# A change to a kernel

A Trainium2 kernel in raw Bass. Each change is traced through the code before it is run; then its result is given, and at the end why.

## The inputs

From the reference program:

~~~python
D_MODEL = 1024
BATCH = 1
SEQ = 512
DEPTH = 1
CONV_WIDTH = D_MODEL
CONV_KERNEL = 31
N_RET_HEADS = 8
RET_QK_DIM = D_MODEL // N_RET_HEADS
RET_V_DIM = 2 * RET_QK_DIM
RET_QK_WIDTH = N_RET_HEADS * RET_QK_DIM
RET_V_WIDTH = N_RET_HEADS * RET_V_DIM
RET_CHUNK = 128
ROPE_BASE = 10000.0
D_FF = 2816
FFN_CONV_KERNEL = 3
LN_EPS = 1e-5
DEEPNORM_ALPHA = (2.0 * DEPTH) ** 0.25
DEEPNORM_BETA = (8.0 * DEPTH) ** -0.25
N_MOD = 6
IN_SIZES = (RET_QK_WIDTH, RET_QK_WIDTH, RET_V_WIDTH, RET_V_WIDTH,
            CONV_WIDTH, CONV_WIDTH, D_MODEL, D_MODEL)
IN_WIDTH = sum(IN_SIZES)
IN_SPLITS = tuple(int(s) for s in np.cumsum(IN_SIZES)[:-1])
_first_inputs = first_inputs
_narrow_inputs = first_inputs
GRID_W = 64
CTX_LEN = 256
D_MIX = D_MODEL
HG_WIDTH = D_MIX // 2
HG_HEAD_DIM = 128
HG_HEADS = HG_WIDTH // HG_HEAD_DIM
ML_WIDTH = D_MIX - HG_WIDTH
ML_HEADS = 4
ML_V_DIM = ML_WIDTH // ML_HEADS
ML_QK_DIM = ML_V_DIM // 2
ML_QK_WIDTH = ML_HEADS * ML_QK_DIM
CONV_K = 3
def setup_inputs(seed=0):
    out = dict(first_inputs(seed))
    for name, value in second_inputs(seed + 1).items():
        if name != "x":
            out[name + "_2"] = value
    for name, value in third_inputs(seed + 2).items():
        if name != "x":
            out[name + "_3"] = value
    return out
def setup_inputs(seed=0):
    import zlib
    import numpy as np
    out = dict(_drawn_inputs(seed))
    spreads = {}
    factors = {'norm1_w_2': 3.003,
     'ml_conv_w_2': 7.916,
     'ml_conv_b_2': 115.197,
     'ml_norm_w_2': 5.507,
     'meta_tokens_3': 4.549,
     'attn_norm_g_3': 8.0,
     'mla_q_norm_g_3': 8.0,
     'w_uq_3': 3.714,
     'mla_kv_norm_g_3': 8.0,
     'ffn_norm_g_3': 8.0,
     'final_norm_g_3': 27.053}
    for name, (base, spread) in spreads.items():
        noise = np.random.default_rng([zlib.crc32(name.encode()), seed]).standard_normal(out[name].shape)
        drawn = base * np.exp(spread * noise) if base else spread * noise
        out[name] = jnp.asarray(drawn.astype(out[name].dtype))
    for name, factor in factors.items():
        out[name] = (out[name] * factor).astype(out[name].dtype)
    return out
~~~

## The kernel

This version passes the check below. Parts that the changes do not touch are left out, as marked.

~~~python
from contextlib import ExitStack
import numpy as np
import concourse.bass as bass
from concourse import mybir
F32 = mybir.dt.float32
F32R = mybir.dt.float32r
U8 = mybir.dt.uint8
I32 = mybir.dt.int32
ALU = mybir.AluOpType
ACT = mybir.ActivationFunctionType
AX = mybir.AxisListType
P = 128
# ... lines 13 to 48 left out
        self.sem, self.base = handle, 0
# ... lines 50 to 61 left out
class Core:
    def __init__(self, nc, ctx, ap):
# ... lines 64 to 87 left out
        self.sq = sb("sq", [P, 3, 512])
        self.rstd = sb("rstd", [P, 512])
        at = nc.sbuf_base
# ... lines 91 to 93 left out
        self.bank = [ctx.enter_context(nc.psum_tensor(f"bank{i}", [P, 512], F32)) for i in range(8)]
# ... lines 95 to 113 left out
        self.more = [sig(f"more{i}") for i in range(13)]
# ... lines 115 to 123 left out
        at = VEC_AT[name]
# ... lines 125 to 128 left out
        if (at, size) not in self.rounded:
# ... lines 130 to 143 left out
        at = m % PARTED * PIECE
        return self.highs[:, at:at + self.pieces[self.dense_at[m]][1]]
    def low(self, m):
        at = m % PARTED * PIECE
# ... lines 148 to 165 left out
    def make_high(self, act, m):
# ... lines 167 to 172 left out
        act.activation(self.high(m), self.raw(n), ACT.Copy).then_inc(self.high_made.sem, 1)
# ... lines 174 to 195 left out
        total, at = len(tiles) * len(cuts), 0
# ... lines 197 to 278 left out
class Dense(Pass):
    def __init__(self, k, name, src, chunks, per=1, act=None, dve=None, counts=None, ready=None, first=None):
        self.k, self.src, self.chunks, self.per = k, src, chunks, per
        self.tiles = k.plan[name]
        self.act_evict, self.dve_evict, self.counts, self.ready = act, dve, counts or {}, ready
# ... lines 284 to 318 left out
    def tensor_step(self, pe, i):
        k, cols = self.k, self.cols
        for n in range(self.per * i, self.per * (i + 1)):
# ... lines 322 to 325 left out
            for m, a, b in self.tiles[n]:
                pe.wait_ge(k.low_made.sem, m + 1)
                high, low = k.high(m), k.low(m)
                for c in range(len(self.chunks)):
                    out = self.bank(n, c)
                    for kk in range(a, b):
                        if n == 0 and c == 0 and self.ready:
                            self.ready(pe, kk - start)
# ... lines 334 to 360 left out
    def __init__(self, k, name, src, rows, act, row=None, **rest):
# ... lines 362 to 418 left out
class Norm(Pass):
    def __init__(self, k, src, whole, nt, n, mean, eps, center, gain=None, post=None, shift=None, parts=None,
                 after=None):
        self.k, self.src, self.whole, self.nt, self.n, self.center = k, src, whole, nt, n, center
        self.gain, self.post, self.shift, self.parts, self.after = gain, post, shift, parts, after
# ... lines 424 to 454 left out
    def squares(self, act):
        k = self.k
        for j in range(self.nt):
            if self.center:
                act.wait_ge(*k.dve_done(j + 1))
            elif self.after:
# ... lines 461 to 527 left out
    def ready(self, eng, j):
        if self.parts:
            eng.wait_ge(*self.k.parted(j + 1 - self.nt))
        elif self.shifts:
# ... lines 532 to 534 left out
class Halves(Pass):
    def __init__(self, k, src, parts, nt):
        self.k, self.src, self.parts, self.nt = k, src, parts, nt
        self.counts = {k.act_done: nt, k.parted: nt}
    def scalar(self, act):
        for j in range(self.nt):
            act.activation(self.parts(j)[0], self.src(j), ACT.Copy).then_inc(self.k.act_done.sem, 1)
# ... lines 542 to 566 left out
class Start(Pass):
# ... lines 568 to 582 left out
        for n, at in enumerate(B1_ROW):
            sp.dma_start(k.arena[0:1, at:at + 1024], ap["b_v"][:, 1024 * n:1024 * (n + 1)]).then_inc(k.loaded.sem, 16)
        sp.dma_start(k.arena[:, B1_QK:B1_QK + 2048].bitcast(I32), ap["masks"]).then_inc(k.masks_in.sem, 16)
    def scalar(self, act):
# ... lines 587 to 591 left out
        act.activation(k.ones_r[:, :], k.mean[0:1, 3, :], ACT.Copy).then_inc(k.constants.sem, 1)
# ... lines 593 to 635 left out
def conv_input(k, src, ready):
# ... lines 637 to 649 left out
    return Dense(k, "w_cpair", src, LAT_ONLY, 2, act_evict, dve_evict, None, ready, first=zeros)
# ... lines 651 to 670 left out
def to_tiles(k, name, src, chunks, func, dst, bias=None, ready=None):
    def act_evict(act, i, d):
        d.done(act, i)
        for c in range(len(chunks)):
            act.activation(dst(i, c), d.bank(i, c), func, **({"bias": k.v(bias, i)} if bias else {})
                           ).then_inc(*d.free(i, c))
    return Dense(k, name, src, chunks, 1, act_evict, ready=ready)
class RowParts(Pass):
    def __init__(self, k, staged):
        self.k, self.staged, self.counts = k, staged, {k.act_done: 2}
    def scalar(self, act):
        k = self.k
        self.staged.evicted(act, 2 * (DT - 1))
        for n, at in enumerate(B1_ROW):
            act.activation(k.stage_r[0:1, 1024 * n:1024 * (n + 1)], k.arena[0:1, at:at + 1024], ACT.Copy
# ... lines 686 to 688 left out
        for n, at in enumerate(B1_ROW):
# ... lines 690 to 692 left out
def conv_out(k, parts, ready):
# ... lines 694 to 696 left out
    return Dense(k, "w_conv_out", lambda kk, c: parts(kk), LAT_ONLY, 1, None, dve_evict, None, ready)
def head_values(k, h):
    return k.a(B1_V + 1024 * h, 4, 256)
def values(k, parts):
    def act_evict(act, i, d):
        d.done(act, i)
        dst = k.arena[:, B1_V + 2048 * i:B1_V + 2048 * (i + 1)].rearrange("p (h t e) -> p h t e", h=2, t=4)
        for t in range(4):
            act.activation(dst[:, :, t, :], d.bank(i, t).rearrange("p (h e) -> p h e", e=256), ACT.Copy
                           ).then_inc(*d.free(i, t))
    def row(i):
        at = B1_ROW[i // 2]
# ... lines 709 to 753 left out
def stage_retention(k):
# ... lines 755 to 760 left out
    at = [0, 512, 896, 1152]
    scale = float(P ** -0.5)
    rotated, scored, summed, mean_in, variance_in = k.more[0:5]
    roped, weighted, centred, normed, inverted = k.more[5:10]
    copied, squared, tabled = k.more[10:13]
    B = k.bank
    where = [(2, 0), (3, 0), (4, 0), (3, 384)]
    with k.nc.Block() as block:
# ... lines 769 to 776 left out
        def _(pe):
# ... lines 778 to 782 left out
            for h in range(RET_HEADS + 1):
                if h < RET_HEADS:
# ... lines 785 to 787 left out
                    for j in range(4):
                        bank, col = where[j]
                        pe.matmul(B[bank][:, col:col + 512 - j * P], qk[:, 2 * h + 1, j * P:(j + 1) * P],
                                  qk[:, 2 * h, j * P:], start=True, stop=True).then_inc(scored.sem, 1)
# ... lines 792 to 800 left out
                if h < RET_HEADS:
# ... lines 802 to 806 left out
                    mm.then_inc(summed.sem, 1)
# ... lines 808 to 814 left out
        def _(act):
            for h in range(RET_HEADS + 1):
# ... lines 817 to 823 left out
                if h < RET_HEADS:
                    act.wait_ge(*summed(h + 1))
                    for e in range(2):
                        act.activation(qk[:, 2 * h + e, :], B[6 + e][:, :], ACT.Copy).then_inc(copied.sem, 1)
# ... lines 828 to 835 left out
        def _(dve):
# ... lines 837 to 849 left out
            for h in range(RET_HEADS + 1):
                if h < RET_HEADS:
                    if h:
                        dve.wait_ge(*summed(h))
                    dve.wait_ge(*tabled(16 * (h + 1)))
                    for j in range(4):
                        bank, col = where[j]
                        dve.wait_ge(*scored(4 * h + (j + 1 if j != 1 else 4)))
# ... lines 858 to 879 left out
    for s, m in ((k.act_done, n), (rotated, n), (scored, 4 * n), (summed, n), (mean_in, n), (variance_in, n),
# ... lines 881 to 907 left out
def retention_gate(k, src):
    r, low, high = k.a(B1_QK, 16, 512), k.r(B1_QK, 16, 512), k.r(B1_V, 16, 512)
    gates = k.stage[:, :, :, :].rearrange("p a b c -> p (a b) c")
    def highs(act, i):
        act.wait_ge(*k.dve_done(i + 1))
        act.activation(high[:, i, :], r[:, i, :], ACT.Copy).then_inc(k.act_done.sem, 1)
# ... lines 914 to 933 left out
def retention_out(k):
# ... lines 935 to 937 left out
    def act_evict(act, i, d):
        act.wait_ge(*k.dve_done(i + 1))
        act.activation(high[:, i, :], k.X[:, i, :], ACT.Copy).then_inc(k.act_done.sem, 1)
# ... lines 941 to 954 left out
def residual(k, name, src, chunks, gate, alpha=1.0, ready=None, reloaded=False, x=None):
# ... lines 956 to 958 left out
    def act_evict(act, i, d):
        if i == 0:
            if reloaded:
                act.wait_ge(*k.loaded(0))
            for n in range(DT):
                act.activation(tile(n, 0), tile(n, 0), ACT.Copy, scale=alpha).then_inc(k.act_done.sem, 1)
# ... lines 965 to 971 left out
    return Dense(k, name, src, chunks, 1, act_evict if alpha != 1.0 else None, dve_evict,
                 {k.act_done: DT} if alpha != 1.0 else None, ready)
# ... lines 974 to 980 left out
def conv_up(k, src, parts, ready):
# ... lines 982 to 985 left out
    def act_evict(act, i, d):
# ... lines 987 to 995 left out
        act.activation(parts(i)[0], y[:, i % 2, 0, :512], ACT.Copy).then_inc(k.act_done.sem, 1)
# ... lines 997 to 1015 left out
    return Dense(k, "w_up", src, LAT_ONLY, 2, act_evict, dve_evict,
                 {k.act_done: 4 * FT, k.dve_done: 3 * FT, k.parted: FT}, ready)
def swiglu(k, name, src, chunks, parts, n, ready):
    widths = [b - a for a, b in chunks]
    at = [sum(widths[:c]) for c in range(len(chunks))]
# ... lines 1021 to 1026 left out
    def act_evict(act, i, d):
# ... lines 1028 to 1034 left out
        act.activation(parts(i)[0], whole(i)[:, :total], ACT.Copy).then_inc(k.act_done.sem, 1)
# ... lines 1036 to 1045 left out
    return Dense(k, name, src, chunks, 2, act_evict, dve_evict, {k.act_done: n, k.parted: n}, ready)
# ... lines 1047 to 1056 left out
def block_one(k):
# ... lines 1058 to 1078 left out
    padded = conv_input(k, h_src, first.ready)
# ... lines 1080 to 1083 left out
              RowParts(k, padded)]
    conv_norm = Norm(k, lambda j: conv_tile(k, j), lambda j: conv_tile(k, j), DT, SEQ, 0, LN_EPS, True,
                     lambda j: k.v("cln_g", j), ACT.Silu, lambda j: k.v("cln_b", j), conv_parts, conv_done)
    passes += [conv_norm, conv_out(k, conv_parts, conv_norm.ready), values(k, h)]
    run(k, passes)
    stage_rope_tables(k)
    stage_retention(k)
    gated, mixed_in = retention_gate(k, h_src), retention_out(k)
    mixed = residual(k, "w_out", h_src, LAT_ONLY, lambda n, c: k.mod1[:, 16 + n:17 + n], ALPHA,
                     parted_before(k, DT), True)
    ln1 = Norm(k, lambda j: k.X[:, j, :], lambda j: k.X[:, j, :], DT, SEQ, 0, LN_EPS, True, lambda j: k.v("ln1_g", j),
               None, lambda j: k.v("ln1_b", j), None, mixed.evicted)
    centred = k.a(B1_HIDDEN, DT, SEQ)
    second = Norm(k, lambda j: k.X[:, j, :], lambda j: centred[:, j, :], DT, SEQ, 0, LN_EPS, True,
                  lambda j: k.gain[:, 1, j:j + 1], None, lambda j: k.mod1[:, 24 + j:25 + j], h, ln1.ready)
    hidden = terms(k, B1_HIDDEN, B1_HIDDEN + FT * SEQ, FT, SEQ)
    up = conv_up(k, h_src, hidden, second.ready)
    down = residual(k, "w_down", lambda kk, c: hidden(kk), LAT_ONLY, lambda n, c: k.mod1[:, 40 + n:41 + n], ALPHA,
                    parted_before(k, FT))
    ln2 = Norm(k, lambda j: k.X[:, j, :], lambda j: k.X[:, j, :], DT, SEQ, 0, LN_EPS, True, lambda j: k.v("ln2_g", j),
               None, lambda j: k.v("ln2_b", j), None, down.evicted)
    return [Vectors(k), gated, LaterGains(k), mixed_in, Reload(k), mixed, ln1, second, up, down, LoadContext(k), ln2]
HEADS2 = 4
CH = 2 * 64
NCH = TOK // CH
B2_HIGH = A_S
B2_LOW = B2_HIGH + DT * TOK
B2_WHOLE = B2_LOW + DT * TOK
B2_WHOLE_CTX = B2_WHOLE + DT * SEQ
B2_HIDDEN = B2_WHOLE
B2_OUT = B2_WHOLE
B2_QG = B2_OUT + 512
B2_F = B2_QG + 8 * 512
B2_V = B2_F + 8 * TOK
B2_WORK = B2_V + 2 * NCH * 512
ML_QP = B2_OUT + 5 * 512
ML_KC = ML_QP + 4 * 660
ML_Q = ML_KC + 2 * 258
ML_K = ML_Q + 2 * 512
ML_O = ML_K + 2 * TOK
ML_RAW = B2_V
ML_OUT = B2_WORK
B3_HIGH = A_S
B3_LOW = B3_HIGH + DT * (META + SEQ)
LAST_HIDDEN = A_S + 8192
BOTH = [(0, CTX), (CTX, TOK)]
class SecondGains(Pass):
    def __init__(self, k):
        self.k, self.counts = k, {k.gained: 2}
    def vector(self, dve):
        k = self.k
        dve.wait_ge(k.mod_done.sem, len(k.mod_at))
        m = k.mod2[:, :, :].rearrange("p t w -> p (t w)")
        dve.tensor_tensor(m, m, k.v("b_mod", 0, 144), ALU.add).then_inc(k.gained.sem, 1)
        dve.wait_ge(*k.gained(1))
        for at, w in ((0, 0), (1, 1), (2, 0), (3, 1), (4, 0)):
            dve.scalar_tensor_tensor(k.gain[:, at, :], k.mod2[:, 24 * (at // 2) + 8:24 * (at // 2) + 16, w], 1.0,
                                     k.v(f"norm{at // 2 + 1}", 0, 8), ALU.add, ALU.mult)
        for at, m, w in ((5, 16, 1), (6, 16, 0), (7, 64, 0)):
            ins = dve.tensor_scalar(k.gain[:, at, :], k.mod2[:, m:m + 8, w], 0.5, None, ALU.mult)
        ins.then_inc(k.gained.sem, 1)
        dve.wait_ge(*k.gained(2))
def values_two(k, src):
    val = k.arena[:, B2_V:B2_V + 2 * NCH * 512].rearrange("p (s t e) -> p s t e", s=2, t=NCH)
    def act_evict(act, i, d):
        d.done(act, i)
        for t in range(NCH):
            act.activation(val[:, i, t, :], d.bank(i, t), ACT.Copy).then_inc(*d.free(i, t))
    return TokenDense(k, "w_v2", src, [P] * NCH, act_evict)
def stage_hgrn(k):
    qg = k.a(B2_QG, 8, 512)
    fpre = k.a(B2_F, 8, TOK)
    val = k.arena[:, B2_V:B2_V + 2 * NCH * 512].rearrange("p (s t e) -> p s t e", s=2, t=NCH)
    out = k.a(B2_OUT, 4, 512)
    pres = [k.arena[:, A_XC + n * TOK:A_XC + (n + 1) * TOK] for n in range(2)]
    keys = [k.arena[:, B2_WORK + n * TOK:B2_WORK + (n + 1) * TOK] for n in range(2)]
    suf = k.arena[:, B2_WORK + 2 * TOK:B2_WORK + 3 * TOK]
    both = [k.arena[:, A_XC + 2 * TOK:A_XC + 2 * TOK + 512], k.arena[:, B2_WORK + 3 * TOK:B2_WORK + 3 * TOK + 512]]
    decayed = k.rstd
    score = k.sq
# ... lines 1164 to 1170 stand in the diff
    levels = 7
    with k.nc.Block() as block:
        @block.vector
        def _(dve):
            for d in range(2):
                dve.memset(score[:, d, :], 0.0)
            dve.tensor_tensor(k.v("lb1", 0, 8), k.v("lb0", 0, 8), k.v("lb1", 0, 8), ALU.subtract
                              ).then_inc(k.dve_done.sem, 1)
            dve.wait_ge(*k.act_done(1))
            dve.tensor_scalar(k.v("lb1", 0, 8), k.v("lb0", 0, 8), -1.0, 1.0, ALU.mult, ALU.add)
        @block.scalar
        def _(act):
            act.wait_ge(*k.dve_done(1))
            act.activation(k.v("lb0", 0, 8), k.v("lb1", 0, 8), ACT.Sigmoid).then_inc(k.act_done.sem, 1)
    k.dve_done.counted(1)
    k.act_done.counted(1)
    links = []
    with k.nc.Block() as block:
        @block.scalar
        def _(act):
            def gates(n):
# ... lines 1192 to 1203 stand in the diff
        @block.tensor
# ... lines 1205 to 1211 stand in the diff
                    t = slice((c - 2) * CH, (c - 1) * CH)
                    pe.matmul(B[4][:, t], val[:, 0, c, h * P:(h + 1) * P], score[:, d, t], start=True, stop=False)
                    mm = pe.matmul(B[4][:, t], state[:, i, :], decayed[:, t], start=False, stop=True)
                mm.then_inc(summed.sem, 1)
            for n, (h, d) in enumerate(units):
# ... lines 1217 to 1224 stand in the diff
                        qx = qg[:, h, t] if lev == 0 else both[lev % 2][:, t]
                        mm = pe.matmul(B[lev % 4][:, t], kx, qx, start=True, stop=True)
                    mm.then_inc(scored.sem, 1)
                    if n and lev == 1:
                        sums(n - 1)
                pe.wait_ge(*ready(9 * n + 9))
                if n:
                    pe.wait_ge(*taken(n))
                for c in range(NCH):
                    mm = pe.transpose(B[4 + c // 4][:, (c % 4) * P:(c % 4 + 1) * P], key[:, c * CH:(c + 1) * CH],
                                      k.ident[:, :])
                mm.then_inc(turned.sem, 1)
                pe.wait_ge(*turn_copied(n + 1))
                for c in range(NCH):
                    mm = pe.matmul(B[6 + c // 4][:, (c % 4) * P:(c % 4 + 1) * P], key_t[:, c, :],
                                   val[:, 0, c, h * P:(h + 1) * P], start=True, stop=True)
                mm.then_inc(kv_done.sem, 1)
            sums(len(units) - 1)
        @block.vector
        def _(dve):
            d_ = k.dve_done
            def link(ins):
                links.append(1)
                ins.then_inc(d_.sem, 1)
                dve.wait_ge(*d_(len(links)))
            def merge(n, lev):
                h, d = units[n]
                dve.wait_ge(*scored(8 * n + lev + 1))
                dve.copy_predicated(score[:, d, :].rearrange("p (c t) -> p c t", t=CH),
                                    k.masks[:, 8 * d + lev:8 * d + lev + 1, :].to_broadcast([P, 4, CH]),
                                    B[lev % 4][:, :].rearrange("p (c t) -> p c t", t=CH)).then_inc(merged.sem, 1)
# ... lines 1256 to 1262 stand in the diff
                    kv = B[6 + c // 4][:, (c % 4) * P:(c % 4 + 1) * P]
                    at = c * CH + (CH - 1 if d == 0 else 0)
                    if i == 1:
                        link(dve.tensor_copy(state[:, i, :], kv))
                    else:
                        link(dve.scalar_tensor_tensor(state[:, i, :], state[:, i - 1, :], pre[:, at:at + 1], kv,
                                                      ALU.mult, ALU.add))
                dve.sem_inc(states.sem, 1)
            def take(n):
                h, d = units[n]
                dve.wait_ge(*summed(n + 1))
                if d == 0:
                    link(dve.tensor_scalar(out[:, h, :], B[4][:, :], float(P ** -0.5), None, ALU.mult))
                else:
                    link(dve.scalar_tensor_tensor(out[:, h, :], B[4][:, :], float(P ** -0.5), out[:, h, :],
                                                  ALU.mult, ALU.add))
                dve.sem_inc(taken.sem, 1)
            for n, (h, d) in enumerate(units):
                pre, key = pres[n % 2], keys[n % 2]
                one = k.v("lb1", 4 * d + h)
                dve.wait_ge(*gated(n + 1))
                dve.tensor_scalar(pre, pre, one, k.v("lb0", 4 * d + h), ALU.mult, ALU.add)
                dve.memset(suf, 1.0)
                link(dve.tensor_scalar(key, key, one, None, ALU.mult))
                dve.sem_inc(ready.sem, 1)
                qh, kh = 1 - d, d
                for lev in range(1, levels + 1):
                    m = 1 << (lev - 1)
                    edge = m - 1 if d == 0 else 0
                    def halves(ap):
                        return ap.rearrange("p (b s m) -> p b s m", s=2, m=m)
                    x = halves(both[lev % 2])
                    q4, p4, s4, k4 = halves(qg[:, h, :]), halves(pre), halves(suf), halves(key)
                    nctx = CTX // (2 * m)
                    if lev > 2:
                        dve.wait_ge(*scored(8 * n + lev - 1))
                    elif n:
                        dve.wait_ge(*scored(8 * n))
                    nb = TOK // (2 * m)
                    at = len(links)
                    links.extend([1, 1, 1])
                    dve.tensor_tensor(x[:, :, kh, :], k4[:, nctx:, kh, :], s4[:, nctx:, kh, :], ALU.mult
                                      ).then_inc(d_.sem, 1)
                    dve.tensor_tensor(x[:, :, qh, :], q4[:, :, qh, :], p4[:, nctx:, qh, :], ALU.mult
                                      ).then_inc(ready.sem, 1)
                    dve.wait_ge(*d_(at + 1))
# ... lines 1309 to 1315 stand in the diff
                    dve.tensor_tensor(p4[:, :, qh, :], p4[:, :, qh, :],
                                      p4[:, :, kh, edge:edge + 1].to_broadcast([P, nb, m]), ALU.mult
                                      ).then_inc(d_.sem, 1)
                    dve.wait_ge(*d_(at + 3))
# ... lines 1320 to 1325 stand in the diff
                dve.tensor_tensor(decayed[:, :], qg[:, h, :], pre[:, CTX:], ALU.mult)
                link(dve.tensor_tensor(key, key, suf, ALU.mult))
                dve.sem_inc(ready.sem, 1)
# ... lines 1329 to 1335 stand in the diff
    run(k, [Norm(k, lambda j, h=h: out[:, h, :], lambda j, h=h: out[:, h, :], 1, 512, 2, RMS_EPS, False,
                 lambda j, h=h: k.v(weight, h)) for h in range(HEADS2)])
    with k.nc.Block() as block:
        @block.vector
        def _(dve):
            for h in range(HEADS2):
                dve.tensor_tensor(out[:, h, :], out[:, h, :], gates[:, h, :], ALU.mult)
def grid(ap):
    return ap.rearrange("p (r c) -> p r c", c=64)
class Zeros(Pass):
    def __init__(self, k):
        self.k, self.counts = k, {k.dve_done: 1}
    def vector(self, dve):
        dve.memset(self.k.arena[:, ML_QP:ML_Q], 0.0).then_inc(self.k.dve_done.sem, 1)
def memory_inputs(k, lat_src, src):
    pads = k.arena[:, ML_QP:ML_QP + 4 * 660].rearrange("p (t r c) -> p t r c", t=4, c=66)
    kctx = k.a(ML_KC, 2, 258)
    mq, mk = k.a(ML_Q, 2, 512), k.a(ML_K, 2, TOK)
    osig = k.a(ML_O, 4, 512)
    raw = k.a(ML_RAW, 4, TOK)
    def queries(act, i, d):
        act.wait_ge(*k.dve_done(0))
        d.done(act, i)
        act.activation(pads[:, i, 1:9, 1:65], grid(d.bank(i)), ACT.Copy).then_inc(*d.free(i))
    def keys(act, i, d):
        d.done(act, i)
        act.activation(kctx[:, i, 1:257], d.bank(i, 0), ACT.Copy).then_inc(*d.free(i, 0))
        act.activation(pads[:, 2 + i, 1:9, 1:65], grid(d.bank(i, 1)), ACT.Copy).then_inc(*d.free(i, 1))
    def outputs(act, i, d):
        d.done(act, i)
        act.activation(osig[:, i, :], d.bank(i), ACT.Sigmoid).then_inc(*d.free(i))
    def conv(dve):
        outs = [grid(mq[:, 0, :]), grid(mq[:, 1, :]), grid(mk[:, 0, CTX:]), grid(mk[:, 1, CTX:])]
        d = k.dve_done
        for t in range(2):
            of_queries.evicted(dve, t)
            for c in range(2):
                of_keys.evicted(dve, t, c)
        for tap in range(9):
            dy, dx = divmod(tap, 3)
            for t in range(4):
                x = pads[:, t, dy:dy + 8, dx:dx + 64]
                if tap:
                    dve.wait_ge(*d(4 * (tap - 1) + t + 1))
                    dve.scalar_tensor_tensor(outs[t], x, k.v("mconv_w", 9 * t + tap), outs[t], ALU.mult, ALU.add
                                             ).then_inc(d.sem, 1)
                else:
                    dve.tensor_scalar(outs[t], x, k.v("mconv_w", 9 * t), k.v("mconv_b", t), ALU.mult, ALU.add
                                      ).then_inc(d.sem, 1)
        for dx in range(3):
            for t in range(2):
                y, x, w = mk[:, t, :CTX], kctx[:, t, dx:dx + CTX], k.v("mconv_w", 9 * (2 + t) + 3 + dx)
                if dx:
                    dve.wait_ge(*d(36 + 2 * (dx - 1) + t + 1))
                    dve.scalar_tensor_tensor(y, x, w, y, ALU.mult, ALU.add).then_inc(d.sem, 1)
                else:
                    dve.tensor_scalar(y, x, w, k.v("mconv_b", 2 + t), ALU.mult, ALU.add).then_inc(d.sem, 1)
    def gates(act, i, d):
        act.wait_ge(*k.dve_done(0))
        for t in range(2):
            act.activation(mq[:, t, :], mq[:, t, :], ACT.Silu)
            act.activation(mk[:, t, :], mk[:, t, :], ACT.Silu)
        d.done(act, 0)
        for c, (a, b) in enumerate(BOTH):
            for g in range(4):
                ins = act.activation(raw[0:4, g, a:b], d.bank(0, c)[32 * g:32 * g + 4], ACT.Identity,
                                     bias=k.v("ml_gb")[32 * g:32 * g + 4])
            ins.then_inc(*d.free(0, c))
    zeros = Zeros(k)
    of_queries = Dense(k, "w_mq", lat_src, LAT_ONLY, 1, queries)
    of_keys = Dense(k, "w_mk", src, BOTH, 1, keys)
    return [zeros, of_queries, of_keys, Dense(k, "w_mo", lat_src, LAT_ONLY, 1, outputs, None, {k.dve_done: 42},
                                              first=conv), Dense(k, "w_gates", src, BOTH, 1, gates)]
def stage_mlstm(k):
    mq, mk = k.a(ML_Q, 2, 512), k.a(ML_K, 2, TOK)
    raw = k.a(ML_RAW, 4, TOK)
    val = k.arena[:, B2_V:B2_V + 2 * NCH * 512].rearrange("p (s t e) -> p s t e", s=2, t=NCH)
    out = k.a(ML_OUT, 4, 512)
    free = k.arena[:, A_S:A_S + 6 * TOK + 48]
    run = free[:, 0:2 * TOK].rearrange("p (d t) -> p d t", t=TOK)
# ... lines 1416 to 1424 left out
    B = k.bank
# ... lines 1426 to 1489 left out
    units = [(h, d) for h in range(HEADS2) for d in range(2)]
    spread, negated, clipped, weighed, scored, probed, summed, absolute, finished, bounded = k.more[0:10]
# ... lines 1492 to 1496 left out
    with k.nc.Block() as block:
        @block.tensor
        def _(pe):
            def sums(pe, n, h, d, j):
# ... lines 1501 to 1507 left out
                pe.matmul(den[:, lo:hi], k.mean[:, 3, :], prob[:, j % 2, lo:hi],
                          start=j == 0, stop=j == NCH - 1).then_inc(summed.sem, 1)
            for n, (h, d) in enumerate(units):
# ... lines 1511 to 1515 left out
                for j in range(NCH):
# ... lines 1517 to 1519 left out
                    pe.matmul(B[2 + j % 2][:, lo:hi], mk[r, h // 2, j * P:(j + 1) * P], mq[r, h // 2, lo:hi],
                              start=True, stop=True).then_inc(scored.sem, 1)
# ... lines 1522 to 1529 left out
        def _(act):
            def denominator(n):
                act.wait_ge(*summed(6 * (n + 1)))
# ... lines 1533 to 1535 left out
            for n, (h, d) in enumerate(units):
# ... lines 1537 to 1540 left out
                act.activation(negm[:, :], B[0][:, :], ACT.Copy, scale=-1.0).then_inc(negated.sem, 1)
# ... lines 1542 to 1558 left out
            denominator(len(units) - 1)
        @block.vector
        def _(dve):
# ... lines 1562 to 1566 left out
            def finish(n):
                h, d = units[n]
# ... lines 1569 to 1578 left out
            for n, (h, d) in enumerate(units):
                dve.wait_ge(*negated(n + 1))
                for j in range(NCH):
# ... lines 1582 to 1590 left out
                    dve.wait_ge(*scored(6 * n + j + 1))
                    dve.wait_ge(*weighed(6 * n + j + 1))
                    if 6 * n + j >= 2:
                        dve.wait_ge(*summed(6 * n + j - 1))
# ... lines 1595 to 1600 left out
            finish(len(units) - 1)
            steps[:] = chain
    n = len(units)
    for s, m in ((spread, n), (negated, n), (clipped, 4 * n), (weighed, 6 * n), (scored, 6 * n), (probed, 6 * n),
                 (summed, 6 * n), (absolute, n), (finished, n), (bounded, n), (d_, len(steps))):
# ... lines 1606 to 1621 left out
def block_two(k, before):
# ... lines 1623 to 1641 left out
    ready = passes[-1].ready
    for n, (a, b) in enumerate(((0, 11), (11, 22))):
        hidden = terms(k, B2_HIDDEN, B2_HIDDEN + (b - a) * TOK, b - a, TOK)
        passes.append(swiglu(k, ("ffn1_w1", n), src, BOTH, hidden, b - a, None if n else ready))
# ... lines 1646 to 1654 left out
    passes.append(to_tiles(k, "w_qg2", lat_src, LAT_ONLY, ACT.Silu, lambda i, c: qg[:, i, :], ready=passes[-1].ready))
    passes.append(to_tiles(k, "w_f2", src, BOTH, ACT.Copy, lambda i, c: fpre[:, i, slice(*BOTH[c])]))
# ... lines 1657 to 1672 left out
    up = swiglu(k, "ffn2_w1", lambda kk, c: h(kk), LAT_ONLY, hidden, FT, third.ready)
# ... lines 1674 to 1680 left out
QB = 5
# ... lines 1682 to 1685 left out
ROWS = [min(P, T3 - P * b) for b in range(QB)]
# ... lines 1687 to 1704 left out
def values_three(k, src):
    v = k.a(A3_V, QB, 512)
    def act_evict(act, i, d):
        d.done(act, i)
        for t in range(QB):
            act.activation(v[:ROWS[t], t, :], d.bank(i, t), ACT.Copy).then_inc(*d.free(i, t))
    return TokenDense(k, "w_vs", src, ROWS, act_evict)
def stage_rope3(k, tiles, rows, rot, cos, sin):
# ... lines 1713 to 1715 left out
    turned, swapped = k.more[0:2]
    with k.nc.Block() as block:
        @block.tensor
        def _(pe):
            for j, x in enumerate(tiles):
# ... lines 1721 to 1725 left out
                mm.then_inc(turned.sem, 1)
        @block.vector
        def _(dve):
            for j, x in enumerate(tiles):
                t = tmp[:rows, j % 2, :]
                dve.wait_ge(*turned(j + 1))
# ... lines 1732 to 1741 left out
    for s, m in ((turned, n), (swapped, n), (k.dve_done, 2 * n)):
        s.counted(m)
def stage_selection(k):
# ... lines 1745 to 1747 left out
    score = k.arena[:, A3_SC:A3_SC + T3]
# ... lines 1749 to 1751 left out
    weighted, scored, rectified, added = k.more[0:4]
    B = k.bank
    units = [(b, h) for b in range(1, QB) for h in range(8)]
    with k.nc.Block() as block:
        @block.tensor
        def _(pe):
# ... lines 1758 to 1760 left out
            for n, (b, h) in enumerate(units):
# ... lines 1762 to 1767 left out
                mm.then_inc(scored.sem, 1)
        @block.scalar
        def _(act):
            for n, (b, h) in enumerate(units):
                act.wait_ge(*scored(n + 1))
# ... lines 1773 to 1779 left out
        def _(dve):
# ... lines 1781 to 1790 left out
            for n, (b, h) in enumerate(units):
                s = score[:ROWS[b], :WIDTH[b]]
# ... lines 1793 to 1812 left out
    n = len(units)
    for s, m in ((weighted, 1), (scored, n), (rectified, n), (added, n), (k.dve_done, weighted.chain)):
        s.counted(m)
def stage_attention(k, query, keyf, value, bias, scale, first_tile, fetch=None):
# ... lines 1817 to 1820 left out
    scored, biased, exped, normed, turned, moved, summed, kept = k.more[0:8]
    B = k.bank
    units = [(b, h) for b in range(QB) for h in range(HEADS3)]
    N = len(units)
    with k.nc.Block() as block:
# ... lines 1826 to 1830 left out
        def _(pe):
            for i in range(N + 3):
                if i < N:
                    n, (b, h) = i, units[i]
# ... lines 1835 to 1839 left out
                    mm.then_inc(scored.sem, 1)
                if 2 <= i < N + 2:
                    n, (b, h) = i - 2, units[i - 2]
# ... lines 1843 to 1849 left out
                    mm.then_inc(turned.sem, 1)
                if i >= 3:
                    n, (b, h) = i - 3, units[i - 3]
# ... lines 1853 to 1859 left out
                    mm.then_inc(summed.sem, 1)
        @block.scalar
        def _(act):
            for i in range(N + 3):
                if 2 <= i < N + 2:
                    n, (b, h) = i - 2, units[i - 2]
                    act.wait_ge(*turned(n + 1))
                    if n >= 2:
                        act.wait_ge(*summed(n - 1))
                    full = min(b + 1, 4)
                    ins = act.activation(p_t[:, n % 2, :full, :ROWS[b]],
                                         B[4][:, :full * P].rearrange("p (t q) -> p t q", q=P)[:, :, :ROWS[b]], ACT.Copy)
                    if b == 4:
                        ins = act.activation(p_t[:ROWS[4], n % 2, 4, :ROWS[b]], B[5][:ROWS[4], :ROWS[b]], ACT.Copy)
                    ins.then_inc(moved.sem, 1)
                if i < N:
                    n, (b, h) = i, units[i]
# ... lines 1877 to 1880 left out
                if i >= 3:
                    n, (b, h) = i - 3, units[i - 3]
                    act.wait_ge(*summed(n + 1))
                    r = slice(64 * (h % 2), 64 * (h % 2) + 64)
                    act.activation(out[r, first_tile + h // 2, b * P:b * P + ROWS[b]], B[6 + n % 2][r, :ROWS[b]],
                                   ACT.Copy).then_inc(kept.sem, 1)
        @block.vector
        def _(dve):
            d = k.dve_done
            for i in range(N + 1):
                if i < N:
                    n, (b, h) = i, units[i]
                    s = s_buf[:ROWS[b], n % 3, :WIDTH[b]]
                    dve.wait_ge(*scored(n + 1))
                    if n >= 3:
                        dve.wait_ge(*turned(n - 2))
# ... lines 1897 to 1903 left out
                if i >= 1:
                    n, (b, h) = i - 1, units[i - 1]
# ... lines 1906 to 1910 left out
    for s in (scored, biased, exped, normed, turned, moved, summed, kept):
        s.counted(N)
    k.dve_done.counted(2 * N)
def stage_latent_projections(k, tables):
# ... lines 1915 to 1930 left out
    with k.nc.Block() as block:
        @block.tensor
        def _(pe):
            for n, (kind, h, c) in enumerate(outs):
# ... lines 1935 to 1942 left out
                elif kind == "k":
# ... lines 1944 to 1950 left out
        def _(act):
            act.activation(km[64:96, 0, :], misc[64:96, :], ACT.Copy)
            for n, (kind, h, c) in enumerate(outs):
                act.wait_ge(*k.pe_done(n + 1))
                cols = slice(c * half, (c + 1) * half)
                if kind == "q":
                    dst, src = qm[:96, h, cols], k.bank[n % 8][:96, :half]
                elif kind == "k":
                    dst, src = km[:64, h, cols], k.bank[n % 8][:64, :half]
                else:
                    dst, src = v[:ROWS[h], h, :], k.bank[n % 8][:ROWS[h], :]
                act.activation(dst, src, ACT.Copy).then_inc(k.act_done.sem, 1)
# ... lines 1963 to 1966 left out
    with k.nc.Block() as block:
        @block.scalar
        def _(act):
            for h in range(1, HEADS3):
                act.activation(km[64:96, h, :], km[64:96, 0, :], ACT.Copy)
def block_three(k, before):
# ... lines 1973 to 1984 left out
    norm = Norm(k, lambda j: k.X[:, j, :], lambda j: whole[:, j, :], DT, SEQ, 0, RMS_EPS, False,
                lambda j: k.v("attn_norm", j), parts=lambda j: (high[:, j, META:], low[:, j, META:]),
                after=before[-1].ready)
    run(k, before + [norm, to_tiles(k, "w_r3", src, CHUNKS3, ACT.Copy, lambda i, c: r[:, i, slice(*CHUNKS3[c])],
                                    ready=norm.ready),
                     values_three(k, rows_src),
                     to_tiles(k, "w_misc", src, CHUNKS3, ACT.Copy, lambda i, c: misc[:, i, slice(*CHUNKS3[c])])])
# ... lines 1992 to 2035 left out
    up = swiglu(k, "w_gu3", lambda kk, c: h(kk), LAT_ONLY, hidden, FT, middle.ready)
# ... lines 2037 to 2040 left out
class Store(Pass):
    def __init__(self, k, last, out):
        self.k, self.last, self.out = k, last, out
    def sync(self, sp):
        k = self.k
        rows = self.out.rearrange("(k p) t -> p k t", p=P)
        for j in range(DT):
            self.last.ready(sp, j)
# ... lines 2049 to 2069 left out
def _constants():
# ... lines 2071 to 2082 left out
    for lev in range(7):
        m = 1 << lev
# ... lines 2085 to 2121 left out
    at = np.cumsum([0, 1024, 1024, 2048, 2048, 1024, 1024, 1024, 1024])
# ... lines 2123 to 2233 left out
~~~

## The check

Each version is built for the chip and then run in the instruction-level simulator with its race detector on. The run must end, and the outputs must be finite and agree with the reference within bounds. A version can fail by a data race, a semaphore race, a deadlock, NaN or inf, wrong values, a read of memory that it has not written, or a refusal by the build. The simulator fills memory that was never written with NaN and refuses most reads of bytes that still belong to an earlier tile.

## Change 1, to the kernel above

~~~diff
--- before.py
+++ after.py
@@ -1164,7 +1164,7 @@
     spare = k.stage[:, :, :, :].rearrange("p a b c -> p (a b c)")
     key_t = spare[:, 0:TOK].rearrange("p (c d) -> p c d", d=P)
     state = spare[:, TOK:2 * TOK].rearrange("p (c d) -> p c d", d=P)
-    gated, ready, scored, merged, turned, turn_copied, kv_done, states, summed, taken = k.more[0:10]
+    gated, ready, scored, merged, turned, turn_copied, kv_done, states, summed, taken, placed = k.more[0:11]
     B = k.bank
     units = [(h, d) for h in range(HEADS2) for d in range(2)]
     order = [[0, 1, 2, 3, 4, 5], [1, 0, 5, 4, 3, 2]]
@@ -1192,12 +1192,26 @@
                 h, d = units[n]
                 act.activation(pres[n % 2], fpre[:, 2 * h + d, :], ACT.Sigmoid)
                 act.activation(keys[n % 2], fpre[:, 2 * h + d, :], ACT.Sigmoid, scale=-1.0).then_inc(gated.sem, 1)
+            def place(n, lev):
+                h, d = units[n]
+                m = 1 << (lev - 1)
+                act.wait_ge(*scored(8 * n + lev + 1))
+                if lev == levels - 1:
+                    act.wait_ge(*merged(6 * n + 6))
+                for at in range(0, P, 2 * m):
+                    s, t = (at, at + m) if d == 0 else (at + m, at)
+                    dst = score[s:s + m, d, :].rearrange("p (c t) -> p c t", t=CH)
+                    src = B[lev % 4][s:s + m, :].rearrange("p (c t) -> p c t", t=CH)
+                    ins = act.activation(dst[:, :, t:t + m], src[:, :, t:t + m], ACT.Copy)
+                ins.then_inc(placed.sem, 1)
             gates(0)
             for n in range(len(units)):
                 if n + 1 < len(units):
                     if n:
                         act.wait_ge(*taken(n))
                     gates(n + 1)
+                place(n, levels - 1)
+                place(n, levels)
                 act.wait_ge(*turned(n + 1))
                 act.activation(flat(key_t[:, 0:4, :]), B[4][:, :], ACT.Copy)
                 act.activation(flat(key_t[:, 4:6, :]), B[5][:, :256], ACT.Copy).then_inc(turn_copied.sem, 1)
@@ -1205,7 +1219,8 @@
         def _(pe):
             def sums(n):
                 h, d = units[n]
-                pe.wait_ge(*merged(8 * n + 8))
+                pe.wait_ge(*merged(6 * n + 6))
+                pe.wait_ge(*placed(2 * n + 2))
                 pe.wait_ge(*states(n + 1))
                 for i in range(2, NCH):
                     c = order[d][i]
@@ -1217,8 +1232,12 @@
                 key = keys[n % 2]
                 for lev in range(levels + 1):
                     pe.wait_ge(*ready(9 * n + lev + 1))
-                    if 8 * n + lev >= 4:
-                        pe.wait_ge(*merged(8 * n + lev - 3))
+                    if lev >= 4:
+                        pe.wait_ge(*merged(6 * n + lev - 3))
+                    elif n and lev < 2:
+                        pe.wait_ge(*merged(6 * n + lev - 1))
+                    elif n:
+                        pe.wait_ge(*placed(2 * n + lev - 3))
                     for c in range(4):
                         t = slice(c * CH, (c + 1) * CH)
                         kx = key[:, CTX + c * CH:CTX + (c + 1) * CH] if lev == 0 else both[lev % 2][:, t]
@@ -1256,7 +1275,6 @@
             def carry(n):
                 h, d = units[n]
                 pre = pres[n % 2]
-                merge(n, levels)
                 dve.wait_ge(*kv_done(n + 1))
                 for i in range(1, NCH):
                     c = order[d][i - 1]
@@ -1309,7 +1327,7 @@
                     dve.tensor_tensor(s4[:, :, kh, :], s4[:, :, kh, :],
                                       p4[:, :, qh, edge:edge + 1].to_broadcast([P, nb, m]), ALU.mult
                                       ).then_inc(d_.sem, 1)
-                    if lev > 1:
+                    if 1 < lev < levels:
                         merge(n, lev - 1)
                     dve.wait_ge(*ready(9 * n + lev + 1))
                     dve.wait_ge(*d_(at + 2))
@@ -1320,6 +1338,8 @@
                     if lev == 1:
                         if n:
                             carry(n - 1)
+                        if n >= 2:
+                            dve.wait_ge(*placed(2 * n - 2))
                         merge(n, 0)
                     if n and lev == 3:
                         take(n - 1)
@@ -1329,7 +1349,7 @@
             carry(len(units) - 1)
             take(len(units) - 1)
     n = len(units)
-    for s, m in ((gated, n), (ready, 9 * n), (scored, 8 * n), (merged, 8 * n), (turned, n), (turn_copied, n),
+    for s, m in ((gated, n), (ready, 9 * n), (scored, 8 * n), (merged, 6 * n), (placed, 2 * n), (turned, n), (turn_copied, n),
                  (kv_done, n), (states, n), (summed, n), (taken, n), (k.dve_done, len(links))):
         s.counted(m)
 def stage_head_norms(k, out, weight, gates):
~~~

### Trace

1. Hunks in order.
 - The signals: `placed` becomes `k.more[10]`.
 - ScalarE: `place(n, lev)` copies blocks of B[2] (lev 6) and B[3] (lev 7) into `score[:, d]`. It waits on `scored` and `merged` and increments `placed`.
 - TensorE `sums`: waits merged(6n+6) and placed(2n+2).
 - TensorE level loop: new bank-reuse waits.
 - VectorE `carry`: loses `merge(n, levels)`.
 - VectorE level loop: merges only for `1 < lev < levels`.
 - VectorE lev 1: waits placed(2n-2) from n=2 on, before `merge(n, 0)`.
 - Counts: merged 6n, placed 2n.

2. Merge count. `merge(n,0)` runs at lev 1, and `merge(n, lev-1)` for lev 2..6 gives levels 1..5. That is six per unit and 48 over eight units, equal to `(merged, 6 * n)`. `place` increments once per call on its last activation: 2 per unit, 16 in all, equal to `(placed, 2 * n)`.

3. Are the copied blocks the masked ones? `pe.matmul(B[lev % 4][:, t], kx, qx)` puts keys on partitions and queries on columns. VectorE writes keys in half `kh = d` and queries in half `qh = 1 - d`, with m = 1 << (lev-1).
 - d=0, lev 6: m=32, at=0 and 64, partitions 0:32 with columns 32:64, and 64:96 with 96:128 of each of four chunks. That is key half 0, query half 1.
 - d=0, lev 7: m=64, partitions 0:64, columns 64:128.
 - d=1, lev 6: partitions 32:64 with columns 0:32, and 96:128 with 64:96.
 - d=1, lev 7: partitions 64:128, columns 0:64.
 These are the whole cross blocks that each level computes. Diagonal and smaller blocks do not overlap them, so a plain copy leaves the other merges intact. The mask-building lines are left out; the halves in the printed writes define the same blocks.

4. Operand legality. ScalarE reads PSUM and writes SBUF. Start partitions are 0, 32, 64, 96 with lengths 32 or 64, and 64 starts only at 0 or 64. Source and destination both have shape [m, 4, m]. Every byte of B[2] and B[3] is written by the four chunk matmuls before `scored` rises.

5. Bank reuse in TensorE, against the last reader of each bank.
 - Unit 0: lev 0..3 have no wait, and lev 4..7 wait merged(1..4), the merges of lev 0..3.
 - Unit 3: lev 0 waits merged(17), the fifth merge of unit 2 (lev 4, bank 0). Lev 1 waits merged(18), its lev 5, bank 1. Lev 2 waits placed(5), the lev 6 copy of unit 2, bank 2. Lev 3 waits placed(6), its lev 7 copy, bank 3. Lev 4 waits merged(19), lev 0 of unit 3.
 - Unit 7: lev 2 waits placed(13), lev 3 placed(14), lev 7 merged(46), its own lev 3.
 Each matches.

6. Can ScalarE and another engine sit in one bank together? `place(n,6)` reads bank 2 after merged(6n+6), so VectorE has finished `merge(n,2)` there. The next `merge(n+1,2)` needs `scored` from a matmul that waited placed(2n+1). Bank 3 behaves the same with placed(2n+2). Transposes go to banks 4 and 5, key-value products to 6 and 7.

7. Two writers of `score[:, d]`. `act.wait_ge(*merged(6 * n + 6))` at lev 6 puts all unit n merges before the copies; lev 7 follows on the same queue, which is strict FIFO, and writes other columns of its partitions. The next unit has the other d, hence another plane. Unit n+2 returns to the plane and waits placed(2(n+2)-2) = placed(2n+2), both copies of unit n. For n=2 this is placed(2), for n=7 placed(12), covering unit 5.

8. The lev 6 copy has two activations and only the second increments. Is the first finished then? The Trainium skill's PSUM page calls the ScalarE queue strict FIFO, and its text attaches completion to the engine instruction; `gates` relies on the same pair form, its `pres` write being covered by the later increment. No engine reordering is described for ScalarE, so the last increment covers both.

9. Does ScalarE overwrite scores that TensorE still reads? `place(n)` needs `sums(n-2)` finished. Loop trip n waits taken(n) for 1 ≤ n ≤ 6, which follows summed(n), covering units up to n-1. Trip 7 skips that branch, but trip 6 waited taken(6), covering `sums(5)`, exactly n-2. Trip 0 and trip 1 have no predecessor on their planes; the initial memset sits in an earlier block. `merge(n,0)` on VectorE follows `take(n-2)`, run in unit n-1 at lev 3.

10. Readers of the complete score. `sums(n)` waits merged(6n+6), placed(2n+2) and states(n+1); for n=7 those are 48, 16, 8. All three are reached.

11. Waits that left with the removed merges: VectorE no longer meets scored(8n+7) at lev 7 nor scored(8n+8) in `carry`.
 - `both[1]` is rewritten at lev 1 of the next unit behind `dve.wait_ge(*scored(8 * n))`, which in that unit's number covers all eight levels. `both[0]` at lev 2 takes the same branch.
 - `key` times `suf`: its level 0 reader is covered by scored(8n+1) in `merge(n,0)`.
 - `decayed`: its reader `sums(n-1)` is covered by `take(n-1)` at lev 3.
 - `state` in `carry(n-1)`: `sums(n-2)` was taken in unit n-1.
 None depended on the removed waits alone.

12. A cycle? ScalarE trip n holds at taken(n) before its copies. `take(n-1)` stands at VectorE lev 3 of unit n, after `merge(n,2)`, which needs TensorE lev 2, which needs placed(2n-1) from ScalarE trip n-1. That trip's copies need only unit n-1 scores and merges. Its `turned(n)` follows from ready(9(n-1)+9), issued before unit n begins. `sums(n-1)` at lev 1 needs placed(2n), also of trip n-1, and states(n) from `carry(n-1)`, which needs kv_done(n), hence turn_copied(n), the end of trip n-1. Every arrow points to an earlier trip.
 Last unit: the copies need scored(63), scored(64) and merged(48). Then come turned(8), kv_done(8), `carry(7)`, `sums(7)`, `take(7)`. It drains.

13. `gates(n+1)` is still behind taken(n), so `pres` and `keys` of unit n-1 are free: `carry(n-1)` waited kv_done(n) and ran before `take(n-1)`.

14. The signal `k.more[10]` exists (`range(13)`). It was `copied` in retention, raised twice per head. Whether its base is advanced afterwards is decided in a left-out line after 880; the printed list there goes on past the cut. In the printed stage, one engine alone raises it.

15. Forecast: the counts, bank waits, plane ownership and block geometry all close. The riskiest new access is ScalarE's write into `score[:, d]` beside VectorE's merges, closed by `act.wait_ge(*merged(6 * n + 6))` and, for reuse, `dve.wait_ge(*placed(2 * n - 2))`. The residual doubt is the unseen base of `k.more[10]`. A pass is expected.

Verdict before the run: it passes the check (chance of passing: 88 in 100).

### Result

The version passed the check. It also gave the right result on a Trainium2 chip.

## Why change 1 passed

A near version failed with a data race:

~~~text
RaceCondition: Single-core race (core 0)
WRITE(sq) without proper synchronization with prior op WRITE(sq) which is DVE instruction #1142, but this WRITE is only synchronized with DVE instructions through #1140.
Prior Instruction I-16216 : DVE CopyPredicated wait:S[more2]>=14 out=[dt.float32@sq_set:[[1536, 128], [1, 512]]] in=[dt.uint8@masks_set+640:[[2048, 128], [0, 4], [1, 128]], dt.float32@bank1_set:[[512, 128], [1, 512]]]  update:S[more3]++1
Current Instruction I-15473 : ACT Activation wait:S[more2]>=15 out=[dt.float32@sq_set+32:[[1536, 32], [128, 4], [1, 32]]] in=[dt.float32@bank2_set+32:[[512, 32], [128, 4], [1, 32]], 0, 1, 0] func=ActivationFunctionType.Copy 
~~~

From that version to this one:

~~~diff
--- before.py
+++ after.py
@@ -1197,6 +1197,6 @@
                 m = 1 << (lev - 1)
                 act.wait_ge(*scored(8 * n + lev + 1))
-                if n >= 2 and lev == levels - 1:
-                    act.wait_ge(*summed(n - 1))
+                if lev == levels - 1:
+                    act.wait_ge(*merged(6 * n + 6))
                 for at in range(0, P, 2 * m):
                     s, t = (at, at + m) if d == 0 else (at + m, at)
@@ -1339,4 +1339,6 @@
                         if n:
                             carry(n - 1)
+                        if n >= 2:
+                            dve.wait_ge(*placed(2 * n - 2))
                         merge(n, 0)
                     if n and lev == 3:
~~~

The easiest place to break is ScalarE writing `score[:, d]` while VectorE still merges into that plane. The destination of `dve.copy_predicated` is all of `score[:, d, :]`, so the checker counts every merge as a write of the whole plane, although the blocks differ.

In the near version `place` waited on `scored`, and from `n >= 2` on `summed(n - 1)`. `scored(8 * n + 7)` follows the merges of levels 0 to 4, since TensorE waits there for `ready(9 * n + 7)`, which VectorE raises after them; neither wait follows the level 5 merge, which VectorE issues after that `ready`. The message shows exactly that pair: a CopyPredicated from bank1 after `more2>=14`, updating `more3` (`merged`), and an Activation from bank2 after `more2>=15`. Adjacent `scored` values with banks 1 and 2 fit levels 5 and 6 of one unit; the destination offset of 32 fits d=0. The mask offset 640 is 5 times 128, which is level 5 of d=0. A plane of d=0 means an even unit, and 14 = base + 8n + 6 with a base of at least 0 then leaves only unit 0, with base 8.

Here `act.wait_ge(*merged(6 * n + 6))` comes after all six merges, level 5 included. In the other direction `dve.wait_ge(*placed(2 * n - 2))` holds `merge(n, 0)` until both copies of unit n-2 are done; that line missing on its own is not run. By the code the order holds without it, since `take(n-2)` in unit n-1 waits for `summed(n-1)`, and `sums(n-2)` waits for `placed(2 * n - 2)`; the wait that removes the reported race is the one on `merged`. The deciding rule, that overlapping writes on two engines need proper synchronization (here a wait), comes from the message. Whether the near version would give wrong data on a chip is not run.

The trace in hindsight. The forecast was right. Step 7 decided it: it names both waits between VectorE's merges and ScalarE's copies, and the near version lacks exactly these. Its values recount: `merged(6 * n + 6)` is the last of six merges per unit, and `placed(2 * n - 2)` gives 2 for n=2 and 12 for n=7, covering units 0 and 5. Steps 5, 9 and 12 also recount, for example placed(5) and placed(6) for unit 3 and merged(46) for unit 7. Step 14 left the base of `k.more[10]` open because the lines are left out; the clean run settles that doubt for this kernel. Step 3 likewise left the mask lines unseen, and the correct values support its block geometry.

To carry over. When part of a buffer's writes moves to another engine, check for a wait in each direction between the two writers, and count a predicated copy as touching its whole destination even where the selected blocks are disjoint.
